# A change to a kernel

A Trainium2 kernel in Tile for eight cores. Each change is traced through the code before it is run; then its result is given, and at the end why.

## The inputs

From the reference program:

~~~python
D_MODEL = 1024
BATCH = 1
SEQ = 2048
DEPTH = 1
CHUNK = 64
GM_BLOCK = 128
GM_HEADS = 4
GM_HEAD_DIM = 128
GM_DIM = GM_HEADS * GM_HEAD_DIM
HG_HEADS = 4
HG_DK = 128
HG_DV = 128
HG_FDIM = HG_HEADS * HG_DK
HG_IDIM = HG_HEADS * HG_DV
N_BRANCH = 2
D_FF = 2816
CONV_W = 3
EPS = 1e-6
TINY = 1e-30
LB_MAX = 0.999
IN_SIZES = (GM_DIM, GM_DIM, HG_FDIM, HG_FDIM, HG_IDIM, HG_IDIM, N_BRANCH * D_MODEL)
IN_COLS = 2 * GM_DIM + 2 * HG_FDIM + 2 * HG_IDIM + N_BRANCH * D_MODEL
kernel_name = "hybrid_gmlp_hgrn2_convffn_trunk"
_drawn_inputs = setup_float32
def setup_float32(seed: int = 0) -> dict:
    key = jax.random.key(0)
    ks = jax.random.split(key, 20)
    f32 = jnp.float32
    def nrm(k, shape, scale):
        return jax.random.normal(k, shape, f32) * scale
    return {
        "x": nrm(ks[0], (BATCH, SEQ, D_MODEL), 1.0),
        "mix_norm": 1.0 + nrm(ks[1], (DEPTH, D_MODEL), 0.05),
        "w_in": nrm(ks[2], (DEPTH, D_MODEL, IN_COLS), D_MODEL ** -0.5),
        "gm_ln_g": 1.0 + nrm(ks[3], (DEPTH, GM_DIM), 0.05),
        "gm_ln_b": nrm(ks[4], (DEPTH, GM_DIM), 0.02),
        "gm_ws": nrm(ks[5], (DEPTH, GM_HEADS, GM_BLOCK, GM_BLOCK), GM_BLOCK ** -0.5),
        "gm_bs": 1.0 + nrm(ks[6], (DEPTH, GM_HEADS, GM_BLOCK), 0.1),
        "hg_lb_logits": nrm(ks[7], (DEPTH, HG_FDIM), 0.5),
        "hg_norm_g": 1.0 + nrm(ks[8], (DEPTH, HG_DV), 0.05),
        "w_br_gm": nrm(ks[9], (DEPTH, GM_DIM, D_MODEL), GM_DIM ** -0.5),
        "w_br_hg": nrm(ks[10], (DEPTH, HG_IDIM, D_MODEL), HG_IDIM ** -0.5),
        "w_out": nrm(ks[11], (DEPTH, D_MODEL, D_MODEL), D_MODEL ** -0.5),
        "ffn_norm": 1.0 + nrm(ks[12], (DEPTH, D_MODEL), 0.05),
        "w_up": nrm(ks[13], (DEPTH, D_MODEL, 2 * D_FF), D_MODEL ** -0.5),
        "conv_w": nrm(ks[14], (DEPTH, CONV_W, 2 * D_FF), CONV_W ** -0.5),
        "conv_b": nrm(ks[15], (DEPTH, 2 * D_FF), 0.02),
        "w_down": nrm(ks[16], (DEPTH, D_FF, D_MODEL), D_FF ** -0.5),
        "final_norm": 1.0 + nrm(ks[17], (D_MODEL,), 0.05),
    }
def setup_float32(seed=0):
    import zlib
    import numpy as np
    out = dict(_drawn_inputs(seed))
    spreads = {}
    factors = {'gm_ln_g': 4.112,
     'gm_ln_b': 8.0,
     'hg_norm_g': 3.474,
     'conv_b': 4.232,
     'gm_bs': 2.955,
     'ffn_norm': 2.711}
    for name, (base, spread) in spreads.items():
        noise = np.random.default_rng([zlib.crc32(name.encode()), seed]).standard_normal(out[name].shape)
        drawn = base * np.exp(spread * noise) if base else spread * noise
        out[name] = __import__('jax').numpy.asarray(drawn.astype(out[name].dtype))
    for name, factor in factors.items():
        out[name] = (out[name] * factor).astype(out[name].dtype)
    return out
def setup_inputs():
    return {k: jnp.asarray(v).astype(jnp.bfloat16) for k, v in setup_float32(0).items()}
~~~

## The kernel

This version passes the check below.

~~~python
import numpy as np
from concourse import mybir, bass
from concourse.masks import make_identity
from concourse.libnrt import PhysicalAddress, get_dma_mask_from_physical, logical_to_physical_core_id
from concourse.kernels.custom_comms.operand import DstId, remote_transfer
AF = mybir.ActivationFunctionType
OP = mybir.AluOpType
F32 = mybir.dt.float32
BF = mybir.dt.bfloat16
D = 1024
TOK = 256
NH = 4
DFF = 2816
EPS = 1e-6
TINY = 1e-30
ALL = [list(range(8))]
def input_shard_spec():
    return {"x": (None, ("core_a", "core_b", "hbm"), None)}
def _rank_table():
    t = np.zeros((8, 128, 24), np.float32)
    for p in range(8):
        for r in range(8):
            t[p, :, r] = 1.0 if r < p else 0.0
            t[p, :, 8 + r] = 0.0 if r < p else 1.0
            t[p, :, 16 + r] = 1.0 if r == p - 1 else 0.0
    return t.reshape(8, 128 * 24)
def _level_masks():
    m = np.zeros((128, 6, 32), np.int32)
    for p in range(128):
        j = p % 32
        for i in range(32):
            m[p, 0, i] = 1 if i == j else 0
            for li, h in enumerate((1, 2, 4, 8, 16)):
                ok = (j // (2 * h) == i // (2 * h)) and (j // h) % 2 == 0 and (i // h) % 2 == 1
                m[p, 1 + li, i] = 1 if ok else 0
    return m
def kernel(tc, ins, outs):
    nc = tc.nc
    PE, V, S, G = nc.tensor, nc.vector, nc.scalar, nc.gpsimd
    out = outs[0]
    x_d = ins["x"]
    w_in = ins["w_in"][0].rearrange("(k p) c -> p k c", p=128)
    w_up = ins["w_up"][0].rearrange("(k p) c -> p k c", p=128)
    w_down = ins["w_down"][0].rearrange("(k p) c -> p k c", p=128)
    w_gm = ins["w_br_gm"][0].rearrange("(k p) c -> p k c", p=128)
    w_hg = ins["w_br_hg"][0].rearrange("(k p) c -> p k c", p=128)
    w_o = ins["w_out"][0].rearrange("(k p) c -> p k c", p=128)
    from contextlib import ExitStack
    ET = mybir.EngineType
    with ExitStack() as es:
        cp = es.enter_context(tc.tile_pool(name="const", bufs=1))
        pp = es.enter_context(tc.tile_pool(name="persist", bufs=1))
        sm_ = es.enter_context(tc.tile_pool(name="small", bufs=8))
        wp = es.enter_context(tc.tile_pool(name="wts", bufs=8))
        ps = es.enter_context(tc.tile_pool(name="psum", bufs=2, space=bass.MemoryType.PSUM))
        es1 = ExitStack()
        sp = es1.enter_context(tc.tile_pool(name="act", bufs=1))
        tp = es1.enter_context(tc.tile_pool(name="tmp", bufs=2))
        ms = ExitStack()
        ms.enter_context(tc.manual_schedule(engines={ET.PE, ET.Activation, ET.DVE, ET.Pool, ET.SP}))
        side = [0]
        def pa4(shape, dt, name):
            return ps.tile(shape, dt, name=name, tag="a", bufs=4)
        def pbc(shape, dt, name):
            side[0] ^= 1
            return ps.tile(shape, dt, name=name, tag="bc"[side[0]])
        def wtile(src):
            t = wp.tile([128, src.shape[1], src.shape[2]], BF, name="w", tag="w")
            nc.sync.dma_start(out=t[:], in_=src)
            return t
        def wgrp(w, c0, n=512):
            return wtile(w[:, :, c0:c0 + n])
        xs = sp.tile([128, 2, D], BF, name="xs")
        nc.sync.dma_start(out=xs[:, 0, :], in_=x_d[0, 0:128, :])
        stg = cp.tile([8, 128], BF, name="stg")
        S.dma_start(out=stg[:], in_=ins["mix_norm"][0].rearrange("(k p) -> k p", p=128))
        nc.sync.dma_start(out=xs[:, 1, :], in_=x_d[0, 128:256, :])
        wf = wp.tile([128, 8, 512], BF, name="w", tag="w")
        for i in range(4):
            nc.sync.dma_start(out=wf[:, 2 * i:2 * i + 2, :], in_=w_in[:, 2 * i:2 * i + 2, 1536:2048])
        wq = wp.tile([128, 8, 512], BF, name="w", tag="w")
        for i in range(2):
            nc.sync.dma_start(out=wq[:, :, 256 * i:256 * i + 256], in_=w_in[:, :, 1024 + 256 * i:1280 + 256 * i])
        wi = wgrp(w_in, 2048)
        wog = wgrp(w_in, 2560)
        mk = cp.tile([128, 6, 32], mybir.dt.int32, name="mk")
        mtab = nc.inline_tensor(_level_masks(), name="level_masks")
        nc.sync.dma_start(out=mk[:], in_=mtab[:, :, :])
        wsn = cp.tile([128, 4, 128], BF, name="wsn")
        nc.sync.dma_start(out=wsn[:], in_=ins["gm_ws"][0].rearrange("h i j -> i h j"))
        sta = cp.tile([128, 128], BF, name="sta")
        stb = cp.tile([57, 128], BF, name="stb")
        taps = ins["conv_w"][0].rearrange("t (c p) -> (t c) p", p=128)
        nc.sync.dma_start(out=sta[:], in_=taps[0:128, :])
        nc.sync.dma_start(out=stb[0:4, :], in_=taps[128:132, :])
        nc.sync.dma_start(out=stb[4:48, :], in_=ins["conv_b"][0].rearrange("(c p) -> c p", p=128))
        nc.sync.dma_start(out=stb[48:56, :], in_=ins["ffn_norm"][0].rearrange("(k p) -> k p", p=128))
        nc.sync.dma_start(out=stb[56:57, :], in_=ins["hg_norm_g"][:, :])
        wgt = [wgrp(w_in, 3072)]
        pid = nc.sync.partition_id()
        rt = cp.tile([128, 24], F32, name="rt")
        rtab = nc.inline_tensor(_rank_table(), name="rank_table")
        nc.sync.dma_start(out=rt[:], in_=rtab[bass.ds(pid, 1), :].rearrange("o (p c) -> (o p) c", p=128))
        bs = cp.tile([128, NH, 128], BF, name="bs")
        nc.sync.dma_start(out=bs[:], in_=ins["gm_bs"][0].partition_broadcast(128))
        lnw = cp.tile([128, 2, 512], BF, name="lnw")
        nc.sync.dma_start(out=lnw[:, 0, :], in_=ins["gm_ln_g"][0].partition_broadcast(128))
        nc.sync.dma_start(out=lnw[:, 1, :], in_=ins["gm_ln_b"][0].partition_broadcast(128))
        warm = cp.tile([128, 512], BF, name="warm")
        epst = cp.tile([128, 1], F32, name="epst")
        V.memset(epst[:], EPS)
        V.memset(warm[:], 0.0)
        ident = cp.tile([128, 128], BF, name="ident")
        make_identity(nc, ident[:])
        onesq = cp.tile([128, 128], BF, name="onesq")
        V.memset(onesq[:], 1.0)
        onesf = cp.tile([128, 128], F32, name="onesf")
        V.memset(onesf[:], 1.0)
        mhalf = cp.tile([128, 8], F32, name="mhalf")
        V.memset(mhalf[:], -0.5)
        zer = cp.tile([128, TOK], F32, name="zer")
        V.memset(zer[:], 0.0)
        bs256 = sp.tile([128, NH, TOK], F32, name="bs256", tag="C4")
        V.memset(bs256[:, :, TOK - 1:TOK], 1.0)
        AS = sp.tile([128, 8, 32], BF, name="AS")
        V.memset(AS[:], 0.0)
        warm1 = cp.tile([128, 1], F32, name="warm1")
        S.activation(warm1[:], epst[:], AF.Sqrt)
        pwm = pa4([128, 512], F32, "pwm")
        for i in range(5):
            PE.matmul(pwm[:], lhsT=warm[:, 0:128], rhs=warm[:], start=True, stop=True)
        g1f = cp.tile([128, 8], F32, name="g1f")
        pg = pa4([128, 8], BF, "pg")
        PE.transpose(pg[:], stg[:], ident[0:8, 0:8])
        st_all = sp.tile([128, 8, 520], BF, name="st_all", tag="big1")
        hal_all = sp.tile([128, 8, 16], BF, name="hal_all")
        ccx = ExitStack()
        cc = ccx.enter_context(tc.collective(replica_groups=ALL, shared_outs=[st_all[:], hal_all[:]], sems=2))
        def rpow(ss, n):
            rr = sm_.tile([128, n], F32, name="rr", tag="rr", bufs=8)
            G.tensor_tensor(rr[:], ss, mhalf[:, 0:n], OP.pow)
            return rr
        def stat(name):
            return sm_.tile([128, 1], F32, name=name, tag="ss", bufs=24)
        def rsq(s_, prev, pr=slice(0, 128)):
            q, r = stat("q"), stat("r")
            S.activation(q[pr, :], s_[pr, :], AF.Sqrt, bias=prev[pr, :], scale=1.0 / D)
            V.reciprocal(r[pr, :], q[pr, :])
            return r
        def transp(src, tags):
            pts = [ps.tile([128, 5 - 2 * i, 128], BF, name="pt", tag=tags[i]) for i in range(2)]
            for kt in range(8):
                PE.transpose(pts[kt // 5][:, kt % 5, :], src[:, kt * 128:(kt + 1) * 128], ident[:])
            return pts
        def evac_T(pts, dst, g):
            for k0, k1 in ((0, 2), (2, 5)):
                V.tensor_tensor(dst[:, k0:k1, :], pts[0][:, k0:k1, :], g[:, k0:k1].unsqueeze(2).broadcast_to([128, k1 - k0, 128]), OP.mult)
            for kk in range(3):
                S.activation(dst[:, 5 + kk, :], pts[1][:, kk, :], AF.Copy, scale=g[:, 5 + kk:6 + kk])
        KORD = (0, 1, 5, 2, 3, 4, 6, 7)
        hR = sp.tile([128, 8, TOK], BF, name="hR", tag="A4")
        hT = sp.tile([128, 8, TOK], BF, name="hT", tag="B4")
        Bp = sp.tile([128, NH, TOK], F32, name="Bp")
        AT = sp.tile([128, NH, 2, 128], BF, name="AT")
        Rs = sp.tile([128, TOK], F32, name="Rs")
        def busy(n):
            for i in range(n):
                PE.matmul(pwm[:], lhsT=warm[:, 0:128], rhs=warm[:], start=True, stop=True)
        cst = cp.tile([128, 185], F32, name="cst")
        wsT = cp.tile([128, 4, 128], BF, name="wsT")
        g2f = cst[:, 176:184]
        gnf = cst[:, 184:185]
        def cwf(t, c):
            return cst[:, t * 44 + c:t * 44 + c + 1]
        G.memset(Bp[:], 1.0)
        G.memset(AT[:], 0.0)
        G.memset(wsT[64:128, :, 0:64], 0.0)
        junkx = sp.tile([128, 2, D], BF, name="junkx", tag="H2")
        def xsum(b):
            sA, sB = stat("sA"), stat("sB")
            S.activation(junkx[:, b, 0:512], xs[:, b, 0:512], AF.Square, accum_out=sA[:])
            V.scalar_tensor_tensor(junkx[:, b, 512:D], xs[:, b, 512:D], 1.0, xs[:, b, 512:D], OP.mult, OP.mult, accum_out=sB[:])
            return sA, sB
        def xroot(sA, sB):
            q = stat("q")
            V.tensor_scalar(sB[:], sB[:], 1.0 / D, EPS, OP.mult, OP.add)
            S.activation(q[:], sA[:], AF.Sqrt, bias=sB[:], scale=1.0 / D)
            return q
        def diag(q):
            r = stat("r")
            V.reciprocal(r[:], q[:])
            d = tp.tile([128, 128], F32, name="dg", tag="dg")
            V.tensor_scalar(d[:], ident[:], r[:], None, OP.mult)
            return d
        x0 = xsum(0)
        q0 = xroot(*x0)
        V.tensor_copy(g1f[:], pg[:])
        pts = transp(xs[:, 0, :], "bc")
        evac_T(pts, hR[:, :, 0:128], g1f)
        d0 = diag(q0)
        x1 = xsum(1)
        pts = transp(xs[:, 1, :], "bc")
        evac_T(pts, hR[:, :, 128:256], g1f)
        q1 = xroot(*x1)
        def spread(b, d):
            PE.matmul(pR[:, b * 128:(b + 1) * 128], lhsT=onesf[:], rhs=d[:], start=True, stop=True)
            S.activation(Rs[:, b * 128:(b + 1) * 128], pR[:, b * 128:(b + 1) * 128], AF.Copy)
        def scale_h(b):
            for eng, k0, k1 in ((V, 0, 5), (G, 5, 8)):
                eng.tensor_tensor(hT[:, k0:k1, b * 128:(b + 1) * 128], hR[:, k0:k1, b * 128:(b + 1) * 128],
                                  Rs[:, b * 128:(b + 1) * 128].unsqueeze(1).broadcast_to([128, k1 - k0, 128]), OP.mult)
        def mmT(dst, w, c, rhs, nk=8, order=None):
            order = order or range(nk)
            for i, kt in enumerate(order):
                PE.matmul(dst, lhsT=w[:, kt, c * 128:(c + 1) * 128], rhs=rhs(kt), start=i == 0, stop=i == nk - 1)
        def unit_T(w, pr):
            p = pa4([128, 2, TOK], F32, "pp")
            for c in range(2):
                mmT(p[:, c, :], w, pr * 2 + c, lambda kt: hT[:, kt, :])
            return p
        def unit_Tb(w, pr):
            p = pa4([128, 2, TOK], F32, "pp")
            for b in range(2):
                for c in range(2):
                    mmT(p[:, c, b * 128:(b + 1) * 128], w, pr * 2 + c, lambda kt: hT[:, kt, b * 128:(b + 1) * 128])
            return p
        def unit_N(w, b):
            p = pa4([128, 512], F32, "pn")
            for kt in range(8):
                PE.matmul(p[:], lhsT=hT[:, kt, b * 128:(b + 1) * 128], rhs=w[:, kt, :], start=kt == 0, stop=kt == 7)
            return p
        fg = sp.tile([128, NH, TOK], F32, name="fg")
        kk_ = sp.tile([128, NH, TOK], F32, name="kk", tag="D4")
        kb = sp.tile([128, NH, TOK], BF, name="kb", tag="E2")
        pf = [pa4([128, 2, TOK], F32, "pp") for _ in range(2)]
        def fmm(ch, t0, n):
            for pr in range(2):
                for c in range(2):
                    for kt in (2 * ch, 2 * ch + 1):
                        f0 = (pr * 2 + c) * 128
                        PE.matmul(pf[pr][:, c, t0:t0 + n], lhsT=wf[:, kt, f0:f0 + 128], rhs=hR[:, kt, t0:t0 + n],
                                  start=kt == 0 and c == 0 and t0 == 0, stop=kt == 7 and c == 1)
        pR = pbc([128, TOK], F32, "pR")
        fmm(0, 0, 128)
        fmm(1, 0, 128)
        spread(0, d0)
        d1 = diag(q1)
        scale_h(0)
        fmm(0, 128, 128)
        fmm(1, 128, 128)
        fmm(2, 0, 256)
        spread(1, d1)
        scale_h(1)
        S.activation(stat("warm")[:], mhalf[:, 0:1], AF.Sigmoid)
        fmm(3, 0, 256)
        def constants():
            pc = pbc([128, 186], BF, "pc")
            PE.transpose(pc[:, 0:128], sta[:], ident[:])
            PE.transpose(pc[:, 128:185], stb[:], ident[0:57, 0:57])
            ptw = pbc([128, 4, 128], BF, "ptw")
            for h in range(4):
                PE.transpose(ptw[:, h, :], wsn[:, h, :], ident[:])
            S.activation(wsT[0:64, :, :], ptw[0:64, :, :], AF.Copy)
            S.activation(wsT[64:128, :, 64:128], ptw[64:128, :, 64:128], AF.Copy)
            S.activation(cst[:], pc[:, 0:185], AF.Copy)
        fz = []
        for pr in range(2):
            p = tp.tile([128, 2, TOK], F32, name="sg", tag="sg")
            V.tensor_tensor(p[:], pf[pr][:], Rs[:].unsqueeze(1).broadcast_to([128, 2, TOK]), OP.mult)
            fz.append(p)
        for pr in range(2):
            p = fz[pr]
            hp = slice(2 * pr, 2 * pr + 2)
            S.activation(fg[:, hp, :], p[:], AF.Sigmoid)
            S.activation(kk_[:, hp, :], p[:], AF.Sigmoid, scale=-1.0)
            V.tensor_scalar(fg[:, hp, :], fg[:, hp, :], TINY, None, OP.max)
            for h in (2 * pr, 2 * pr + 1):
                V.tensor_tensor_scan(out=bs256[:, h, 0:TOK - 1][:, ::-1], data0=fg[:, h, 1:TOK][:, ::-1],
                                     data1=zer[:, 0:TOK - 1], initial=1.0, op0=OP.mult, op1=OP.max)
            V.tensor_tensor(kb[:, hp, :], kk_[:, hp, :], bs256[:, hp, :], OP.mult)
        st_mine = sp.tile([128, 520], BF, name="st_mine")
        V.tensor_tensor(st_mine[:, 512:520].bitcast(F32), bs256[:, :, 0], fg[:, :, 0], OP.mult)
        qq = sp.tile([128, NH, TOK], F32, name="qq", tag="ya")
        Mq = tp.tile([128, NH, TOK], BF, name="Mq", tag="M", bufs=5)
        Mk = tp.tile([128, NH, TOK], BF, name="Mk", tag="M", bufs=5)
        S.activation(Mk[:], kk_[:], AF.Copy)
        for pr in range(2):
            p = unit_T(wq, pr) if pr else unit_Tb(wq, pr)
            sg = tp.tile([128, 2, TOK], F32, name="sg", tag="sg")
            S.activation(sg[:], p[:], AF.Sigmoid)
            V.tensor_tensor(qq[:, 2 * pr:2 * pr + 2, :], sg[:], p[:], OP.mult)
        Fp = fg
        ATf = AT[:].rearrange("p h b i -> p (h b) i")
        AX = sp.tile([128, NH, 128], BF, name="AX")
        def lv(t, h):
            return t[:].rearrange("p h t -> p (h t)").rearrange("p (n two s) -> p n two s", two=2, s=h)
        Ms = {}
        def lvl_vec(li, fill=None):
            hs = 1 << li
            n = NH * TOK // (2 * hs)
            M = tp.tile([128, NH, TOK], BF, name="M", tag="M", bufs=5)
            Ms[li] = M
            if hs == 1:
                S.activation(lv(M, hs)[:, :, 0, :], lv(kk_, hs)[:, :, 0, :], AF.Copy)
            else:
                G.tensor_tensor(lv(M, hs)[:, :, 0, :], lv(kk_, hs)[:, :, 0, :], lv(Bp, hs)[:, :, 0, :], OP.mult)
            if hs < 128:
                G.tensor_tensor(lv(Bp, hs)[:, :, 0, :], lv(Bp, hs)[:, :, 0, :],
                                lv(Fp, hs)[:, :, 1, hs - 1:hs].broadcast_to([128, n, hs]), OP.mult)
            V.tensor_tensor(lv(M, hs)[:, :, 1, :], lv(qq, hs)[:, :, 1, :], lv(Fp, hs)[:, :, 1, :], OP.mult)
            if fill is not None:
                fill()
            V.tensor_tensor(lv(Fp, hs)[:, :, 1, :], lv(Fp, hs)[:, :, 1, :],
                            lv(Fp, hs)[:, :, 0, hs - 1:hs].broadcast_to([128, n, hs]), OP.mult)
        pls = {}
        def lvl_small(key, mk_s, mk_m):
            p = pbc([128, 8, 32], F32, "psm")
            pls[key] = p
            for h in range(NH):
                for b in range(2):
                    for s in range(4):
                        t0 = b * 128 + s * 32
                        PE.matmul(p[s * 32:(s + 1) * 32, h * 2 + b, :], lhsT=mk_s[:, h, t0:t0 + 32], rhs=mk_m[:, h, t0:t0 + 32],
                                  start=True, stop=True, tile_position=(0, s * 32))
        def lvl_sel(key):
            V.copy_predicated(AS[:], mk[:, key:key + 1, :].broadcast_to([128, 8, 32]), pls.pop(key)[:])
        def lvl_big(li):
            M = Ms[li]
            if li == 5:
                p = pbc([128, 8, 32], F32, "p32")
                for h in range(NH):
                    for b in range(2):
                        for s in (0, 2):
                            t0 = b * 128 + s * 32
                            PE.matmul(p[s * 32:(s + 1) * 32, h * 2 + b, :], lhsT=M[:, h, t0:t0 + 32], rhs=M[:, h, t0 + 32:t0 + 64],
                                      start=True, stop=True, tile_position=(0, s * 32))
                for s in (0, 2):
                    S.activation(ATf[s * 32:(s + 1) * 32, :, (s + 1) * 32:(s + 2) * 32], p[s * 32:(s + 1) * 32, :, :], AF.Copy)
            elif li == 6:
                p = pbc([128, 8, 64], F32, "p64")
                for h in range(NH):
                    for b in range(2):
                        t0 = b * 128
                        PE.matmul(p[0:64, h * 2 + b, :], lhsT=M[:, h, t0:t0 + 64], rhs=M[:, h, t0 + 64:t0 + 128], start=True, stop=True)
                S.activation(ATf[0:64, :, 64:128], p[0:64, :, :], AF.Copy)
            else:
                p = pbc([128, NH, 128], F32, "p128")
                for h in range(NH):
                    PE.matmul(p[:, h, :], lhsT=M[:, h, 0:128], rhs=M[:, h, 128:256], start=True, stop=True)
                S.activation(AX[:], p[:], AF.Copy)
        gts = sp.tile([128, 16, TOK], BF, name="gts", tag="big2")
        def gate(u):
            p = unit_T(wgt[u // 2], u % 2)
            S.activation(gts[:, 2 * u:2 * u + 2, :], p[:], AF.Sigmoid)
        vv = sp.tile([128, 2, 512], BF, name="vv")
        kbT = sp.tile([128, NH, 2, 128], BF, name="kbT", tag="F2")
        og = sp.tile([128, 2, 512], BF, name="og")
        def ogate(b):
            p = unit_N(wog, b)
            sg = tp.tile([128, 512], F32, name="sg", tag="sg")
            S.activation(sg[:], p[:], AF.Sigmoid)
            def mul():
                V.tensor_tensor(og[:, b, :], sg[:], p[:], OP.mult)
            return mul
        S.activation(Mq[:], qq[:], AF.Copy)
        lvl_vec(0)
        for b in range(2):
            p = unit_N(wi, b)
            S.activation(vv[:, b, :], p[:], AF.Copy)
        pk = pbc([128, NH, 2, 128], BF, "pk")
        for h in range(NH):
            for b in range(2):
                PE.transpose(pk[:, h, b, :], kb[:, h, b * 128:(b + 1) * 128], ident[:])
        lvl_vec(1, lambda: V.tensor_copy(kbT[:], pk[:]))
        og0 = ogate(0)
        pS = pbc([128, NH, 128], F32, "pS")
        for h in range(NH):
            for b in range(2):
                PE.matmul(pS[:, h, :], lhsT=kbT[:, h, b, :], rhs=vv[:, b, h * 128:(h + 1) * 128], start=b == 0, stop=b == 1)
        S.activation(st_mine[:, 0:512], pS[:].rearrange("p h e -> p (h e)"), AF.Copy)
        lvl_small(0, Mk, Mq)
        lvl_small(1, Ms[0], Ms[0])
        lvl_vec(2, og0)
        n = cc.remote_dma_broadcast_einops(st_all[:], st_mine[:], remote_sem=cc.sems[0], repeat="R p f -> S p R f")
        gsync = cp.tile([1, 8], BF, name="gsync")
        nc.sync.dma_start(out=gsync[:], in_=st_mine[0:1, 0:8])
        wgt.append(wgrp(w_in, 3584))
        wgt.append(wgrp(w_in, 4096))
        wgt.append(wgrp(w_in, 4608))
        wv = wgrp(w_in, 512)
        wu = wgrp(w_in, 0)
        wgm = wtile(w_gm)
        whg = wtile(w_hg)
        wo = [wgrp(w_o, 0), wgrp(w_o, 512)]
        lvl_sel(0)
        og1 = ogate(1)
        constants()
        lvl_vec(3, og1)
        lvl_sel(1)
        gate(0)
        lvl_vec(4)
        lvl_small(2, Ms[1], Ms[1])
        lvl_small(3, Ms[2], Ms[2])
        lvl_sel(2)
        lvl_sel(3)
        gate(1)
        dall = sp.tile([128, 8, 4], F32, name="dall")
        cw = sp.tile([128, 7, 4], F32, name="cw")
        Sf = sp.tile([128, NH, 128], F32, name="Sf")
        Sb = sp.tile([128, NH, 128], BF, name="Sb")
        def fold(r):
            for h in range(NH):
                if r == 0:
                    V.tensor_scalar(Sf[:, h, :], st_all[:, 0, h * 128:(h + 1) * 128], cw[:, 0, h:h + 1], None, OP.mult)
                else:
                    V.scalar_tensor_tensor((Sb if r == 6 else Sf)[:, h, :], st_all[:, r, h * 128:(h + 1) * 128], cw[:, r, h:h + 1],
                                           Sf[:, h, :], OP.mult, OP.add)
        def state_w():
            cc.wait_inc(cc.sems[0], n, acquire=[st_all[:]])
            V.tensor_tensor(dall[:], st_all[:, :, 512:520].bitcast(F32), rt[:, 0:8].unsqueeze(2).broadcast_to([128, 8, 4]), OP.mult)
            V.memset(cw[:, 6, :], 1.0)
            V.tensor_tensor(dall[:], dall[:], rt[:, 8:16].unsqueeze(2).broadcast_to([128, 8, 4]), OP.add)
            for h in range(NH):
                V.tensor_tensor_scan(out=cw[:, 0:6, h][:, ::-1], data0=dall[:, 1:7, h][:, ::-1],
                                     data1=zer[:, 0:6], initial=1.0, op0=OP.mult, op1=OP.max)
            V.tensor_tensor(cw[:], cw[:], rt[:, 0:7].unsqueeze(2).broadcast_to([128, 7, 4]), OP.mult)
        lvl_vec(5)
        gate(2)
        lvl_vec(6, state_w)
        lvl_small(4, Ms[3], Ms[3])
        lvl_small(5, Ms[4], Ms[4])
        lvl_sel(4)
        gate(3)
        lvl_vec(7, lambda: fold(0))
        lvl_sel(5)
        for q in range(4):
            V.tensor_copy(ATf[q * 32:(q + 1) * 32, :, q * 32:(q + 1) * 32], AS[q * 32:(q + 1) * 32, :, :])
        gate(4)
        lvl_big(5)
        lvl_big(6)
        E = sp.tile([128, NH, TOK], BF, name="E", tag="E2")
        V.tensor_tensor(E[:], qq[:], Fp[:], OP.mult)
        gate(5)
        lvl_big(7)
        for r in range(1, 7):
            fold(r)
        gate(6)
        gate(7)
        vln = sp.tile([128, 2, 512], BF, name="vln")
        ug = sp.tile([128, NH, TOK], BF, name="ug", tag="G2")
        ub = sp.tile([128, NH, TOK], BF, name="ub")
        bT = sp.tile([128, NH, TOK], BF, name="bT", tag="F2")
        aT = sp.tile([128, NH, TOK], BF, name="aT", tag="H2")
        vst = {}
        def vmm(b):
            p = unit_N(wv, b)
            ge = tp.tile([128, 512], F32, name="ge", tag="ge")
            S.activation(ge[:], p[:], AF.Gelu)
            vst[b] = ge
        def vstat(b):
            ge = vst[b]
            st6 = tp.tile([128, 6], F32, name="st6", tag="st6")
            V.bn_stats(st6[:], ge[:])
            mv = tp.tile([128, 2], F32, name="mv", tag="mv")
            V.bn_aggr(mv[:], st6[:])
            V.tensor_scalar(mv[:, 1:2], mv[:, 1:2], EPS, None, OP.add)
            vst[b] = (ge, rpow(mv[:, 1:2], 1))
            V.scalar_tensor_tensor(ge[:], ge[:], mv[:, 0:1], lnw[:, 0, :], OP.subtract, OP.mult)
        def vnorm(b):
            ge, rs = vst[b]
            V.scalar_tensor_tensor(vln[:, b, :], ge[:], rs[:], lnw[:, 1, :], OP.mult, OP.add)
        def ugelu(pr):
            p = unit_T(wu, pr)
            S.activation(ug[:, 2 * pr:2 * pr + 2, :], p[:], AF.Gelu)
            for h in (2 * pr, 2 * pr + 1):
                G.tensor_tensor(ub[:, h, :].rearrange("p (b i) -> p b i", b=2), ug[:, h, :].rearrange("p (b i) -> p b i", b=2),
                                bs[:, h:h + 1, :].broadcast_to([128, 2, 128]), OP.mult)
        hgo = {}
        def hg_out(b):
            po = pbc([128, NH, 128], F32, "po")
            for h in range(NH):
                hs_ = slice(h * 128, (h + 1) * 128)
                PE.matmul(po[:, h, :], lhsT=AT[:, h, b, :], rhs=vv[:, b, hs_], start=True, stop=False)
                if b == 1:
                    PE.matmul(po[:, h, :], lhsT=AX[:, h, :], rhs=vv[:, 0, hs_], start=False, stop=False)
                PE.matmul(po[:, h, :], lhsT=E[:, h, b * 128:(b + 1) * 128], rhs=Sb[:, h, :], start=False, stop=True)
            m4 = tp.tile([128, NH], F32, name="m4", tag="m4")
            for h in range(NH):
                sq = tp.tile([128, 128], BF, name="sq", tag="sq", bufs=2)
                S.activation(sq[:], po[:, h, :], AF.Square, accum_out=m4[:, h:h + 1])
            V.tensor_scalar(m4[:], m4[:], 1.0 / 128.0, EPS, OP.mult, OP.add)
            hgo[b] = (po, rpow(m4[:], NH))
        def hg_norm(b):
            po, rm = hgo[b]
            bn = tp.tile([128, NH, 128], BF, name="bn", tag="bn")
            for h in range(NH):
                V.scalar_tensor_tensor(bn[:, h, :], po[:, h, :], rm[:, h:h + 1], og[:, b, h * 128:(h + 1) * 128], OP.mult, OP.mult)
            hgo[b] = bn
        def hg_T(b):
            bn = hgo[b]
            pt2 = pbc([128, NH, 128], BF, "pt2")
            for h in range(NH):
                PE.transpose(pt2[:, h, :], bn[:, h, :], ident[:])
            V.tensor_scalar(bT[:, :, b * 128:(b + 1) * 128], pt2[:], gnf, None, OP.mult)
        hg_out(0)
        vmm(0)
        hg_norm(0)
        hg_out(1)
        vstat(0)
        vmm(1)
        hg_T(0)
        hg_norm(1)
        vstat(1)
        ugelu(0)
        hg_T(1)
        vnorm(0)
        vnorm(1)
        ugelu(1)
        S.activation(stat("warm")[:], epst[:], AF.Sqrt)
        for h in range(NH):
            pm = (pa4 if h < 2 else pbc)([128, TOK], F32, "pm")
            for b in range(2):
                PE.matmul(pm[:, b * 128:(b + 1) * 128], lhsT=vln[:, b, h * 128:(h + 1) * 128], rhs=wsT[:, h, :], start=True, stop=True)
            V.tensor_tensor(aT[:, h, :], pm[:], ug[:, h, :], OP.mult)
        yT = sp.tile([128, 8, TOK], BF, name="yT", tag="C4")
        ya = sp.tile([128, 8, TOK], BF, name="ya", tag="ya")
        for c in range(8):
            pb = pa4([128, TOK], F32, "pb")
            mmT(pb[:], whg, c, lambda kt: bT[:, kt, :], nk=4)
            V.tensor_tensor(ya[:, c, :], pb[:], gts[:, 8 + c, :], OP.mult)
            if c < 4:
                G.tensor_tensor(aT[:, c, :], aT[:, c, :], ub[:, c, :], OP.add)
        for c in range(8):
            pa = pa4([128, TOK], F32, "pa")
            mmT(pa[:], wgm, c, lambda kt: aT[:, kt, :], nk=4)
            t2 = tp.tile([128, TOK], BF, name="t2", tag="t2", bufs=3)
            V.tensor_tensor(t2[:], pa[:], gts[:, c, :], OP.mult)
            (G if c % 2 == 0 else V).tensor_tensor(yT[:, c, :], ya[:, c, :], t2[:], OP.add)
        wup = {}
        def load_up(c4):
            n = 512 if c4 < 5 else 256
            wup[c4] = (wgrp(w_up, c4 * 512, n), wgrp(w_up, DFF + c4 * 512, n))
        load_up(0)
        wdt = [pp.tile([128, 4, D], BF, name="wd0")]
        def load_down(c4):
            n = 4 if c4 < 5 else 2
            nc.sync.dma_start(out=wdt[c4][:], in_=w_down[:, c4 * 4:c4 * 4 + n, :])
        load_down(0)
        load_up(1)
        up2a = wgrp(w_up, 1024)
        xm = pp.tile([128, 2, D], F32, name="xm")
        h2n = sp.tile([128, 2, D], BF, name="h2n", tag="D4")
        h2T = pp.tile([128, 8, 2 + TOK], BF, name="h2T")
        halo = sp.tile([128, 16], BF, name="halo")
        wst = {}
        def wout(b, c0, n, last=False):
            p = pa4([128, n], F32, "pw")
            if last:
                PE.matmul(p[:], lhsT=ident[:], rhs=xs[:, b, c0:c0 + n], start=True, stop=False)
            for kt in range(8):
                PE.matmul(p[:], lhsT=yT[:, kt, b * 128:(b + 1) * 128], rhs=wo[c0 // 512][:, kt, c0 % 512:c0 % 512 + n],
                          start=kt == 0 and not last, stop=kt == 7)
            if last:
                return p
            def add():
                V.tensor_tensor(xm[:, b, c0:c0 + n], p[:], xs[:, b, c0:c0 + n], OP.add)
            return add
        def wsq(b, c0, n, src=None, eng=None):
            junk = tp.tile([128, 512], BF, name="junk", tag="junk", bufs=2)
            s = stat("s")
            if eng is V:
                V.scalar_tensor_tensor(junk[:, 0:n], xm[:, b, c0:c0 + n], 1.0, xm[:, b, c0:c0 + n], OP.mult, OP.mult, accum_out=s[:])
            else:
                S.activation(junk[:, 0:n], xm[:, b, c0:c0 + n] if src is None else src, AF.Square, accum_out=s[:])
            if c0 + n < D:
                t = stat("t")
                V.tensor_scalar(t[:], s[:], 1.0 / D, wst[b][:] if b in wst else EPS, OP.mult, OP.add)
                wst[b] = t
            else:
                if src is not None:
                    V.tensor_copy(xm[:, b, c0:c0 + n], src)
                wst[b] = rsq(s, wst[b])
        def wnorm(b):
            rr = wst[b]
            for c0, c1 in ((0, 384), (384, 640)):
                V.tensor_scalar(h2n[:, b, c0:c1], xm[:, b, c0:c1], rr[:], None, OP.mult)
            S.activation(h2n[:, b, 640:D], xm[:, b, 640:D], AF.Copy, scale=rr[:])
        wout(1, 0, 512)()
        wsq(1, 0, 512)
        wout(1, 512, 512)()
        wsq(1, 512, 512)
        wnorm(1)
        wout(0, 0, 512)()
        wsq(0, 0, 512)
        nh = []
        def send_halo():
            V.tensor_copy(halo[:].rearrange("p (k t) -> p k t", t=2), h2T[:, :, TOK:TOK + 2])
            nh.append(cc.remote_dma_broadcast_einops(hal_all[:], halo[:], remote_sem=cc.sems[1], repeat="R p f -> S p R f"))
        add = wout(0, 512, 256)
        p1 = transp(h2n[:, 1, :], "bb")
        evac_T(p1, h2T[:, :, 130:258], g2f)
        add()
        wsq(0, 512, 256, eng=V)
        pl = wout(0, 768, 256, True)
        send_halo()
        wsq(0, 768, 256, pl[:])
        wnorm(0)
        NPRE = 3
        zt = [0]
        def ztile():
            zt[0] = (zt[0] + 1) % 3
            if zt[0] == 0:
                return ps.tile([128, 2 + TOK], F32, name="pz", tag="c")
            return pa4([128, 2 + TOK], F32, "pz")
        pre = {}
        for c in range(NPRE):
            if c == NPRE - 1:
                pts0 = transp(h2n[:, 0, :], "bb")
            pre[c] = []
            for k in range(2):
                p = ztile()
                pre[c].append(p)
                mmT(p[:, 130:258], wup[0][k], c, lambda kt: h2T[:, kt, 130:258])
        evac_T(pts0, h2T[:, :, 2:130], g2f)
        S.activation(stat("warm")[:], epst[:], AF.Silu)
        cc.wait_inc(cc.sems[1], nh[0], acquire=[hal_all[:]])
        hsel = sp.tile([128, 8, 16], F32, name="hsel")
        V.tensor_tensor(hsel[:], hal_all[:], rt[:, 16:24].unsqueeze(2).broadcast_to([128, 8, 16]), OP.mult)
        hred = sp.tile([128, 16], F32, name="hred")
        V.tensor_reduce(hred[:], hsel[:].rearrange("p r c -> p c r"), mybir.AxisListType.X, OP.add)
        V.tensor_copy(h2T[:, :, 0:2], hred[:].rearrange("p (k t) -> p k t", t=2))
        ccx.close()
        es1.close()
        p2 = es.enter_context(tc.tile_pool(name="ffn", bufs=1, reuse_waits="tile"))
        t2p = es.enter_context(tc.tile_pool(name="ffntmp", bufs=4, reuse_waits="tile"))
        actT = p2.tile([128, 22, TOK], BF, name="actT")
        wdt += [p2.tile([128, 4 if i < 5 else 2, D], BF, name=f"wd{i}") for i in range(1, 6)]
        fo = [p2.tile([128, D], BF, name=f"fo{b}") for b in range(2)]
        fn = p2.tile([128, D], BF, name="fn")
        xf = []
        oall = [p2.tile([128, 8, D], BF, name=f"oall{b}") for b in range(2)]
        acc0 = [ps.tile([128, 512], F32, name="acc", tag="b") for _ in range(2)]
        def conv(c, p):
            t = t2p.tile([128, TOK], F32, name="cz", tag="cz", bufs=6)
            S.activation(t[:], p[:, 2:2 + TOK], AF.Identity, bias=cwf(3, c), scale=cwf(2, c))
            V.scalar_tensor_tensor(t[:], p[:, 1:1 + TOK], cwf(1, c), t[:], OP.mult, OP.add)
            V.scalar_tensor_tensor(t[:], p[:, 0:TOK], cwf(0, c), t[:], OP.mult, OP.add)
            return t
        def down(dst, b, kt, c0, n):
            PE.matmul(dst, lhsT=actT[:, kt, b * 128:(b + 1) * 128], rhs=wdt[kt // 4][:, kt % 4, c0:c0 + n],
                      start=kt == 0, stop=kt == 21)
        nc.sync.dma_start(out=gsync[:], in_=halo[0:1, 0:8])
        wup[2] = (up2a, wgrp(w_up, DFF + 1024))
        for c in range(22):
            c4, j = divmod(c, 4)
            if j == 0 and c4 < 5:
                load_down(c4 + 1)
                if 2 < c4 + 2 < 6:
                    load_up(c4 + 2)
            if c < NPRE:
                for k in range(2):
                    mmT(pre[c][k][:, 2:130], wup[0][k], c, lambda kt: h2T[:, kt, 2:130], order=KORD)
                for k in range(2):
                    mmT(pre[c][k][:, 0:2], wup[0][k], c, lambda kt: h2T[:, kt, 0:2])
                pz = pre[c]
            else:
                pz = []
                for k in range(2):
                    p = ztile()
                    mmT(p[:], wup[c4][k], j, lambda kt: h2T[:, kt, :])
                    pz.append(p)
            tg = conv(c, pz[0])
            tv = conv(22 + c, pz[1])
            sg = t2p.tile([128, TOK], BF, name="sgf", tag="sgf", bufs=3)
            S.activation(sg[:], tg[:], AF.Silu)
            (G if c < 21 else V).tensor_tensor(actT[:, c, :], sg[:], tv[:], OP.mult)
            if c >= 3:
                for hf in range(2):
                    down(acc0[hf][:], 0, c - 3, hf * 512, 512)
        nc.sync.dma_start(out=fn[:], in_=ins["final_norm"][:].partition_broadcast(128))
        for b in range(2):
            xf.append(p2.tile([128, D], F32, name=f"xf{b}"))
        S.activation(stat("warm")[:], onesq[:, 0:1], AF.Sqrt)
        def fin_add(b, pr, src, c0, n):
            sl = slice(c0, c0 + n)
            V.tensor_tensor(xm[pr, b, sl], src, xm[pr, b, sl], OP.add)
            V.tensor_tensor(xf[b][pr, sl], xm[pr, b, sl], fn[pr, sl], OP.mult)
        def fin_sum(b, pr, c0, n, src):
            junk = t2p.tile([128, 512], BF, name="junk", tag="junk", bufs=2)
            s = stat("s")
            S.activation(junk[pr, 0:n], src, AF.Square, accum_out=s[pr, :])
            return s
        def fin_sq(b, pr, c0, n, prev):
            s = fin_sum(b, pr, c0, n, xm[pr, b, c0:c0 + n])
            if c0 + n < D:
                t = stat("t")
                V.tensor_scalar(t[pr, :], s[pr, :], 1.0 / D, EPS if prev is None else prev[pr, :], OP.mult, OP.add)
                return t
            return rsq(s, prev, pr)
        SPLIT = {(0, 0, 128): ((V, 512, 768), (V, 0, 512), (S, 768, D)),
                 (1, 0, 64): ((V, 0, 512), (V, 512, 768), (S, 768, D)),
                 (1, 64, 128): ((V, 0, 256), (V, 256, 512), (S, 512, 768), (S, 768, D))}
        def fin_scale(b, pr, rr):
            for eng, c0, c1 in SPLIT[b, pr.start, pr.stop]:
                if eng is V:
                    V.tensor_scalar(fo[b][pr, c0:c1], xf[b][pr, c0:c1], rr[pr, :], None, OP.mult)
                else:
                    S.activation(fo[b][pr, c0:c1], xf[b][pr, c0:c1], AF.Copy, scale=rr[pr, :])
        xhl = p2.tile([128, 2, 256], BF, name="xhl")
        G.tensor_copy(xhl[:, 0, :], xm[:, 1, 768:D])
        G.tensor_tensor(xhl[:, 1, :], xm[:, 1, 768:D], xhl[:, 0, :], OP.subtract)
        def down_T(p, t0, q, i, k0=0, k1=22, start=True, stop=True):
            d0 = (2 * q + i) * 128
            for kt in range(k0, k1):
                PE.matmul(p, lhsT=wdt[kt // 4][:, kt % 4, d0:d0 + 128], rhs=actT[:, kt, t0:t0 + 64],
                          start=kt == 0 and start, stop=kt == 21 and stop)
        ybt = {}
        for st in (0, 64):
            ybt[st] = [p2.tile([128, 2, 128], BF, name=f"yb{st}_{i}") for i in range(2)]
            for t in ybt[st]:
                G.memset(t[:], 0.0)
        def back(yb):
            p = ps.tile([128, 256], BF, name="pz", tag="c")
            for i in range(2):
                PE.transpose(p[:, i * 128:(i + 1) * 128], yb[:, i, :], ident[:])
            return p
        for kt in (19, 20):
            for hf in range(2):
                down(acc0[hf][:], 0, kt, hf * 512, 512)
        lo, hi, al = slice(0, 64), slice(64, 128), slice(0, 128)
        parts = [(lo, 128, q) for q in range(4)] + [(hi, 192, q) for q in range(4)]
        ybs, tt, ta = {}, {0: None, 64: None}, None
        def turn(i):
            pr, t0, q = parts[i]
            p = back(ybs[i])
            fin_add(1, pr, p[pr, :], q * 256, 256)
        def stats(i):
            pr, t0, q = parts[i]
            tt[pr.start] = fin_sq(1, pr, q * 256, 256, tt[pr.start])
            if q == 3:
                fin_scale(1, pr, tt[pr.start])
        for i, (pr, t0, q) in enumerate(parts):
            p = pa4([128, 2, 64], F32, "py")
            ph = [p[:, 0, :], p[:, 1, :]]
            yb = ybt[pr.start][i % 2]
            ybs[i] = yb
            if i == 7:
                ph[1] = pa4([128, 64], F32, "py")[:]
            if i == 0:
                down_T(ph[0], t0, q, 0, 0, 21)
                down_T(ph[1], t0, q, 1, 0, 8, start=False)
                for hf in range(2):
                    down(acc0[hf][:], 0, 21, hf * 512, 512)
                for hf in range(2):
                    sl = slice(hf * 512, hf * 512 + 512)
                    V.tensor_tensor(xm[:, 0, sl], acc0[hf][:], xm[:, 0, sl], OP.add)
                    if hf == 0:
                        V.tensor_tensor(xf[0][:, sl], xm[:, 0, sl], fn[:, sl], OP.mult)
                down_T(ph[0], t0, q, 0, 21, 22, stop=False)
                down_T(ph[1], t0, q, 1, 8, 22)
            else:
                down_T(ph[0], t0, q, 0)
                if i != 2:
                    turn(i - 1)
                if i == 7:
                    S.activation(yb[:, 0, pr], ph[0], AF.Copy)
                down_T(ph[1], t0, q, 1)
                if i == 2:
                    turn(i - 1)
            if i == 7:
                S.activation(yb[:, 1, pr], ph[1], AF.Copy)
            else:
                S.activation(yb[:, :, pr], p[:], AF.Copy)
            if i == 0:
                ta = fin_sq(0, al, 0, 512, None)
                V.tensor_tensor(xf[0][:, 512:D], xm[:, 0, 512:D], fn[:, 512:D], OP.mult)
                ta = fin_sq(0, al, 512, 512, ta)
            if i == 1:
                fin_scale(0, al, ta)
            if i > 0:
                stats(i - 1)
        p = ps.tile([128, 256], F32, name="pz", tag="c")
        for i in range(2):
            PE.matmul(p[:], lhsT=ident[:], rhs=xhl[:, i, :], start=i == 0, stop=False)
        for i in range(2):
            PE.matmul(p[:, i * 128:(i + 1) * 128], lhsT=ybs[7][:, i, :], rhs=ident[:], start=False, stop=i == 1)
        sl_ = fin_sum(1, hi, 768, 256, p[hi, :])
        V.tensor_tensor(xf[1][hi, 768:D], p[hi, :], fn[hi, 768:D], OP.mult)
        fin_scale(1, hi, rsq(sl_, tt[64], hi))
        ms.close()
        pieces = [(0, al, 768, 256), (0, al, 512, 256), (0, al, 0, 512), (1, lo, 0, 512), (1, lo, 512, 512)]
        pieces += [(1, hi, 0, 256), (1, hi, 512, 256), (1, hi, 256, 256), (1, hi, 768, 256)]
        own = {0: (0, al), 3: (1, lo), 5: (1, hi)}
        ov = out.rearrange("o (r b p) d -> p (o r) b d", r=8, b=2)
        with tc.collective(replica_groups=ALL, shared_outs=[o[:] for o in oall], sems=9) as c2:
            for arm in tc.SwitchCoreId([ET.Pool, ET.SP, ET.Activation], n=256):
                lg = int(arm.logical)
                rank = lg % 8
                base = lg - rank
                root = PhysicalAddress.from_phys(logical_to_physical_core_id(base, arm.node_id_4, trn_type="TRN2"))
                def mask_from(r):
                    return get_dma_mask_from_physical(
                        logical_to_physical_core_id(base + r, arm.node_id_4, trn_type="TRN2"), root.phys)
                total = sum(bin(mask_from(r)).count("1") for r in range(1, 8))
                if rank == 0:
                    c2.wait_entry_barrier(synchronizes=[o[:] for o in oall])
                    for i, (b, pr, c0, n) in enumerate(pieces):
                        sl = slice(c0, c0 + n)
                        if i in own:
                            ob, op = own[i]
                            nc.sync.dma_start(out=ov[op, 0, ob, :], in_=fo[ob][op, :])
                        c2.wait_inc(c2.sems[i], total, acquire=[oall[b][pr, :, sl]])
                        nc.sync.dma_start(out=ov[pr, 1:8, b, sl], in_=oall[b][pr, 1:8, sl])
                    continue
                for i, (b, pr, c0, n) in enumerate(pieces):
                    sl = slice(c0, c0 + n)
                    c2.remote_dma_fused([remote_transfer(
                        dst_ids=[DstId(rid=root.rid, pnc=root.pnc)], dma_engine_mask=mask_from(rank),
                        remote_sem=c2.sems[i].sem, src=fo[b][pr, sl], dst=oall[b][pr, rank, sl])])
~~~

## The check

Each version is built for the chip and then run in the instruction-level simulator with its race detector on. The run must end, and the outputs must be finite and agree with the reference within bounds. A version can fail by a data race, a semaphore race, a deadlock, NaN or inf, wrong values, a read of memory that it has not written, or a refusal by the build. The simulator fills memory that was never written with NaN and refuses most reads of bytes that still belong to an earlier tile. Tile gives a tile its slot at its first write; tiles of one tag take their slots in the order in which the code first writes them, while other ready work may be reordered; a deadlock over slots is found when the kernel is built.

## Change 1, to the kernel above

~~~diff
--- before.py
+++ after.py
@@ -465,10 +465,10 @@
             V.bn_aggr(mv[:], st6[:])
             V.tensor_scalar(mv[:, 1:2], mv[:, 1:2], EPS, None, OP.add)
             vst[b] = (ge, rpow(mv[:, 1:2], 1))
-            V.scalar_tensor_tensor(ge[:], ge[:], mv[:, 0:1], lnw[:, 0, :], OP.subtract, OP.mult)
+            (V if b else G).scalar_tensor_tensor(ge[:], ge[:], mv[:, 0:1], lnw[:, 0, :], OP.subtract, OP.mult)
         def vnorm(b):
             ge, rs = vst[b]
-            V.scalar_tensor_tensor(vln[:, b, :], ge[:], rs[:], lnw[:, 1, :], OP.mult, OP.add)
+            (V if b else G).scalar_tensor_tensor(vln[:, b, :], ge[:], rs[:], lnw[:, 1, :], OP.mult, OP.add)
         def ugelu(pr):
             p = unit_T(wu, pr)
             S.activation(ug[:, 2 * pr:2 * pr + 2, :], p[:], AF.Gelu)
@@ -507,13 +507,13 @@
         hg_norm(0)
         hg_out(1)
         vstat(0)
+        vnorm(0)
         vmm(1)
         hg_T(0)
         hg_norm(1)
         vstat(1)
         ugelu(0)
         hg_T(1)
-        vnorm(0)
         vnorm(1)
         ugelu(1)
         S.activation(stat("warm")[:], epst[:], AF.Sqrt)
~~~

### Trace

1. The diff by hunk.
   - Hunk 1, `vstat`: the centring `scalar_tensor_tensor` on `ge`, with scalar `mv[:, 0:1]` and tensor `lnw[:, 0, :]`, goes to G for b=0 and stays on V for b=1.
   - Hunk 1, `vnorm`: the op writing `vln[:, b, :]` from `ge`, `rs` and `lnw[:, 1, :]` changes engine in the same way.
   - Hunk 2: `vnorm(0)` moves from after `hg_T(1)` to directly after `vstat(0)`, before `vmm(1)`. No semaphore, tag, shape or index changes.

2. Operands of the two G instructions. `ge` is `tp.tile([128, 512], F32)`, `mv` is `[128, 2]` F32, `lnw` is a BF tile in `cp`, `rs` is the `[128, 1]` F32 tile from `sm_`, and `vln` is a BF tile in `sp`. None of these pools is PSUM; only `ps` is. The Trainium skill says GpSimd cannot touch PSUM at all; here the PSUM tile `p` of `unit_N(wv, b)` is read only by `S.activation(ge[:], p[:], AF.Gelu)`. That rule is met. Both tensors and scalars start at partition 0, with free size 512 on each side.

3. Does G accept `scalar_tensor_tensor` with a pointer scalar and the ops subtract, mult and add? The printed code uses G for `tensor_tensor` (pow, mult, add, subtract), `memset` and `tensor_copy`, never this instruction. The Trainium skill does not say that it is refused on Pool, nor that it is accepted. Its VectorE rules on start quadrants are met anyway, all starts being 0. This is the open point of legality; no printed line turns it into a failure.

4. Definitions after the move. `vmm(0)` sets `vst[0] = ge`. `vstat(0)` reads it, then sets `vst[0] = (ge, rpow(...))`. The moved `vnorm(0)` unpacks that pair. `vmm(1)` afterwards sets only `vst[1]`, `vstat(1)` makes it a pair, and `vnorm(1)` unpacks it. No key is read in the wrong form.

5. The b=0 data chain. S writes `ge`; V `bn_stats` reads it; V `bn_aggr` writes `mv`; V `tensor_scalar` rewrites `mv[:, 1:2]`; G pow writes `rr`; G centres `ge` in place using `mv[:, 0:1]`; G writes `vln[:, 0, :]`. Could G overwrite `ge` while `bn_stats` still reads it? That is a WAR across engines on one tile, and Tile tracks it; `mv` also depends on `bn_stats`. `manual_schedule` fixes engine order; the kernel writes no waits for such pairs as S-to-V on `ge`, so they are generated.

6. Is G to G safe? The Trainium skill warns that consecutive Pool instructions are not a barrier between Q7 cores when one reads partitions another core wrote. `rr`, `ge` and `vln` are accessed at partition p for partition p, so core k reads its own 16 partitions. Tile also tracks the RAW on `rr` and `ge`.

7. Queue order on G around the hunk: pow of `hg_out(0)`, pow of `hg_out(1)`, pow of `vstat(0)`, centre 0, norm 0, pow of `vstat(1)`, then four `ub` products across the two `ugelu` calls. Could this make a cycle? G's centre waits on V's `tensor_scalar` in `vstat(0)`, which waits on S's Gelu of `vmm(0)`, all issued earlier. V's `hg_norm(1)` waits on G's pow of `hg_out(1)`, which lies ahead of the new work. V's centre 1 does not read G's output; `vnorm(1)` waits on pow 1, which follows norm 0, itself dependent only on earlier work. Every wait points backwards in program order, so no cycle forms.

8. Slots. Tag `ge` has two buffers and exactly two tiles; so have `st6` and `mv`. Moving the last reader of `ge` 0 earlier delays no release. `rr` has eight buffers: four tiles in all (`hg_out` twice, `vstat` twice), so none is recycled. `vln` is untagged with one tile.

9. Readers of `vln`. `PE.matmul(pm[...], lhsT=vln[:, b, ...])` runs after both `vnorm` calls in program order; b=0 now comes from G and b=1 from V. PE needs both, and the two halves are disjoint bytes: `[:, 0, :]` and `[:, 1, :]`. `lnw` is read only, loaded by two DMAs long before.

10. Values. The formula is unchanged: (ge − mean)·g, then ·rs + b, with the same output dtypes. Any rounding difference of engine is far below bf16 bounds. The DVE–GpSimd shared port costs time, not values.

11. Weighing. No race, cycle, slot or naming fault was found. The riskiest new access is G's in-place write of `ge`, closed by the dependence through `mv` on `bn_stats`. The residual risk is a build refusal of the instruction on Pool, on which no printed line decides. The forecast is a pass.

Verdict before the run: it passes the check (chance of passing: 77 in 100).

### Result

The version was refused by the build.

~~~text
ValueError: I-1044: Engine Pool is invalid for TensorScalarPtr instruction. Must be DVE. A scalar_tensor_tensor runs only on the Vector engine (DVE), and the compiler refuses the program. Use nc.vector.scalar_tensor_tensor
~~~

## Trying a fix

The build stops with I-1044: Pool is invalid for TensorScalarPtr, and scalar_tensor_tensor runs only on DVE. Change 1 picks the engine with `(V if b else G)` in two places. `vstat(0)` therefore issues the centring with scalar `mv[:, 0:1]` on G, and `vnorm(0)` issues the write of `vln[:, 0, :]` with scalar `rs` on G. Every other scalar_tensor_tensor in the code is on V. Step 3 left this point open. A repair that keeps the b=0 arithmetic on G has to use a form that Pool takes. Each fused instruction splits into two `G.tensor_tensor` calls, with the [128, 1] scalar broadcast along the free dimension, as `lvl_vec` already does on G. Both lines need it: mending one alone leaves the same refusal at the other.

~~~diff
--- before.py
+++ after.py
@@ -466,8 +466,16 @@
             V.tensor_scalar(mv[:, 1:2], mv[:, 1:2], EPS, None, OP.add)
             vst[b] = (ge, rpow(mv[:, 1:2], 1))
-            (V if b else G).scalar_tensor_tensor(ge[:], ge[:], mv[:, 0:1], lnw[:, 0, :], OP.subtract, OP.mult)
+            if b:
+                V.scalar_tensor_tensor(ge[:], ge[:], mv[:, 0:1], lnw[:, 0, :], OP.subtract, OP.mult)
+            else:
+                G.tensor_tensor(ge[:], ge[:], mv[:, 0:1].broadcast_to([128, 512]), OP.subtract)
+                G.tensor_tensor(ge[:], ge[:], lnw[:, 0, :], OP.mult)
         def vnorm(b):
             ge, rs = vst[b]
-            (V if b else G).scalar_tensor_tensor(vln[:, b, :], ge[:], rs[:], lnw[:, 1, :], OP.mult, OP.add)
+            if b:
+                V.scalar_tensor_tensor(vln[:, b, :], ge[:], rs[:], lnw[:, 1, :], OP.mult, OP.add)
+            else:
+                G.tensor_tensor(ge[:], ge[:], rs[:].broadcast_to([128, 512]), OP.mult)
+                G.tensor_tensor(vln[:, b, :], ge[:], lnw[:, 1, :], OP.add)
         def ugelu(pr):
             p = unit_T(wu, pr)
~~~

Only `tensor_tensor` reaches G now, with subtract, mult and add, mixed F32 and BF operands and step-0 broadcasts, all of which the kernel already uses there. Intermediates stay F32 in `ge`, so the values hold. No tile is added, and all operands start at partition 0. The chain runs in order on G and waits only on earlier work. The remaining risks are the two-dimensional `broadcast_to` and a second fault that the refusal hid; both look small. Chance of passing: 92 in 100.

The patched version passed the check.

The build now accepts the program, and the check passes with the outputs within bounds; the patched version was not run on a chip. The patch cures the fault for the check: G keeps the b=0 centring and the b=0 write of `vln`, and the early `vnorm(0)` stays. It gives up the fused form, so two instructions on G become four. No run tested the mend of either function alone. The code shows no other place to mend.

## Why change 1 failed

The rule that decides the case comes from the build's message: `scalar_tensor_tensor` belongs to the Vector engine alone. The choice between V and G takes G for b=0 in `vstat` and again in `vnorm`, and each of the two breaks the rule by itself.

Before the change both lines named V outright. G was given other forms only, `tensor_tensor` among them.

On a chip. The build refuses this version, so no program exists and nothing reaches a chip.

The trace in hindsight. Step 3 asked the right question and then dropped it. It noted that G runs `tensor_tensor`, `memset` and `tensor_copy` but "never this instruction", and closed with "no printed line turns it into a failure". It let the absence of a printed prohibition stand for permission.

The printed code gave a strong hint, not proof: every `scalar_tensor_tensor` of the passing kernel stands on V, and the lines that choose between G and V, such as `(G if c % 2 == 0 else V).tensor_tensor(...)`, do so only for `tensor_tensor`. Step 11 did name "a build refusal of the instruction on Pool" as the residual risk, but still forecast a pass, at 77 in 100.

The refusal by itself tested none of the other steps. The patched version keeps the early call and the arithmetic that the change moved to G. Its pass agrees with steps 4, 7 and 8, which found no fault in the names, the queue order or the slots.

To carry over. When a change moves an instruction from V to G, check that this exact instruction form is allowed on Pool. `scalar_tensor_tensor` is refused there, although `tensor_tensor` is accepted.
